# A change to a kernel

A Trainium2 kernel in raw Bass. Each change is traced through the code before it is run; then its result is given, and at the end why.

## The inputs

From the reference program:

~~~python
D_MODEL = 1024
BATCH = 1
SEQ = 1024
DEPTH = 1
DEC_BATCH = 8
DEC_SEQ = 16
PAST_LEN = 256
CHUNK = 64
N_META = 16
Q_BLOCK = 128
RWKV_HEAD_DIM = 64
RWKV_WIDTH = D_MODEL // 2
RWKV_HEADS = RWKV_WIDTH // RWKV_HEAD_DIM
DECAY_LORA = 64
AAA_LORA = 64
GATE_LORA = 128
DECAY_SCALE = 0.6065306597126334
V_HEAD = 64
MLA_WIDTH = D_MODEL - RWKV_WIDTH
MLA_HEADS = MLA_WIDTH // V_HEAD
Q_LORA = 384
KV_LORA = 256
QK_NOPE = 64
QK_ROPE = 32
ATTN_SCALE = (QK_NOPE + QK_ROPE) ** -0.5
ROPE_THETA = 10000.0
MIX_WIDTH = RWKV_WIDTH + MLA_WIDTH
C_RWKV = 3 * RWKV_WIDTH + DECAY_LORA + AAA_LORA + GATE_LORA
C_MLA = Q_LORA + KV_LORA + QK_ROPE
C_IN = C_RWKV + C_MLA
D_FF = 4 * D_MODEL
LN_EPS = 1e-5
RMS_EPS = 1e-6
GN_EPS = 64e-5
DEEPNORM_ALPHA = (2.0 * DEPTH) ** 0.25
DEEPNORM_BETA = (8.0 * DEPTH) ** -0.25
NEG_INF = -1e30
kernel_name = 'hymba_rwkv7_mla_streaming_encoder_step'
~~~

The reference program's inputs, by name, type and shape:

~~~text
x_prompt: float32 [1, 1024, 1024]
x_sample: float32 [8, 16, 1024]
cache_mla_latent: float32 [1, 8, 256, 256]
cache_mla_rope: float32 [1, 8, 256, 32]
state_rwkv: float32 [1, 8, 8, 64, 64]
state_shift: float32 [1, 8, 1, 1792]
meta_tokens: float32 [16, 1024]
ln_in_g: float32 [1024]
ln_in_b: float32 [1024]
w_in: float32 [1, 1024, 2464]
mu_shift: float32 [1, 1792]
w_decay_up: float32 [1, 64, 512]
decay_base: float32 [1, 512]
w_aaa_up: float32 [1, 64, 512]
aaa_base: float32 [1, 512]
w_gate_up: float32 [1, 128, 512]
k_k: float32 [1, 512]
k_a: float32 [1, 512]
r_k: float32 [1, 512]
gn_g: float32 [1, 512]
gn_b: float32 [1, 512]
q_norm_g: float32 [1, 384]
w_qb: float32 [1, 384, 768]
kv_norm_g: float32 [1, 256]
w_kvb: float32 [1, 256, 1024]
mla_out_g: float32 [1, 512]
w_out: float32 [1, 1024, 1024]
ln1_g: float32 [1, 1024]
ln1_b: float32 [1, 1024]
w_up: float32 [1, 1024, 4096]
w_down: float32 [1, 4096, 1024]
ln2_g: float32 [1, 1024]
ln2_b: float32 [1, 1024]
~~~

## The kernel

This version passes the check below. Parts that the changes do not touch are left out, as marked.

~~~python
from contextlib import ExitStack
import numpy as np
import concourse.bass as bass
from concourse import mybir
F32 = mybir.dt.float32
F32R = mybir.dt.float32r
I32 = mybir.dt.int32
ALU = mybir.AluOpType
ACT = mybir.ActivationFunctionType
X = mybir.AxisListType.X
P = 128
D = 1024
KD = D // P
META = 16
SEQ = 1024
# ... lines 16 to 18 left out
PROMPT = META + SEQ
TOKENS = PROMPT + SAMPLE
HEADS, HD = 8, 64
W = HEADS * HD
PAIRS = HEADS // 2
LORA = 64
C_RWKV = 3 * W + 2 * LORA + P
Q_LORA, KV_LORA, ROPE, NOPE = 384, 256, 32, 64
C_IN = C_RWKV + Q_LORA + KV_LORA + ROPE
QH = NOPE + ROPE
D_FF = 4 * D
ALPHA = 2.0 ** 0.25
LN_EPS, RMS_EPS, GN_EPS = 1e-5, 1e-6, 64e-5
DECAY = 0.6065306597126334
SCALE = QH ** -0.5
RSQRT_SEED = 0x5F3759DF
TILES = [(0, META)] + [(META + P * i, P) for i in range(SEQ // P + 1)]
# ... lines 36 to 51 left out
def rsqrt(dve, step, y, x, t):
    step(dve.tensor_scalar(t.bitcast(I32), x.bitcast(I32), 1, None, ALU.arith_shift_right))
    step(dve.tensor_scalar(y.bitcast(I32), t.bitcast(I32), -1.0, float(RSQRT_SEED), ALU.mult, ALU.add))
    for _ in range(3):
        step(dve.tensor_tensor(t, y, y, ALU.mult))
        step(dve.scalar_tensor_tensor(t, t, -0.5, x, ALU.mult, ALU.mult))
        step(dve.scalar_tensor_tensor(y, t, 1.5, y, ALU.add, ALU.mult))
# ... lines 59 to 65 left out
    for _ in range(times):
        pe.matmul(out, w, moving, start=True, stop=True)
def bcast(row, n=P):
    return row.rearrange("(a n) -> a n", a=1).broadcast_to([n, row.shape[-1]])
CH = C_IN // 8
# ... lines 71 to 73 left out
CS = CH // N_STRIP
# ... lines 75 to 92 left out
def phase_project(nc, io, M):
    with ExitStack() as ctx:
        def sb(name, shape, dt=F32):
            return ctx.enter_context(nc.sbuf_tensor(name, shape, dt))
        S = Semaphores(nc, io["semaphores"], "a_")
# ... lines 98 to 102 left out
        stats, mean, rstd, tmp = sb("a_st", [P, 2, 12]), sb("a_mv", [P, 2, 2]), sb("a_rs", [P, 2]), sb("a_t", [P, 2])
# ... lines 104 to 127 left out
        def _(sp):
# ... lines 129 to 135 left out
            def store_p(done, c, slot, w):
                t0, n = tokens(w)
                sp.wait_ge(S("p_drained"), done + 1)
                if w == META_W:
                    for g in range(N_STRIP):
                        cols = bass.ds(c * CH + CS * g, CS)
# ... lines 142 to 147 left out
            def pair(c, more):
                for half in range(2):
                    for m, w in enumerate(tiles_of(half, more)):
# ... lines 151 to 158 left out
                        if not more and (half, m) == (1, EARLY + 1):
                            for i in range(EARLY):
                                t0, n = TILES[i]
# ... lines 162 to 167 left out
            def load_shifted(i):
                t0, n = TILES[i]
# ... lines 170 to 207 left out
        def _(pool):
            pool.memset(zero[:, :], 0.0).then_inc(S("zero_set"), 1)
            for w in range(NW):
                t0, n = tokens(w)
# ... lines 212 to 216 left out
        def _(act):
# ... lines 218 to 260 left out
        def _(dve):
# ... lines 262 to 266 left out
            def moments(batch):
                w0, w1 = batch
                for w in range(w0, w1):
                    n, t = tokens(w)[1], w - w0
                    dve.wait_ge(S(f"x_landed{w % RING}"), 16 * (w // RING + 1))
                    step(dve.bn_stats(stats[0:n, t, 0:6], x[w % RING][0:n, 0:512]))
                    step(dve.bn_stats(stats[0:n, t, 6:12], x[w % RING][0:n, 512:1024]))
                    step(dve.bn_aggr(mean[0:n, t, 0:2], stats[0:n, t, 0:12]))
            def scales(batch):
                w0, w1 = batch
                n, m = max(tokens(w)[1] for w in range(w0, w1)), w1 - w0
                step(dve.tensor_scalar(mean[0:n, 0:m, 1], mean[0:n, 0:m, 1], LN_EPS, None, ALU.add))
                rsqrt(dve, step, rstd[0:n, 0:m], mean[0:n, 0:m, 1], tmp[0:n, 0:m])
# ... lines 280 to 329 left out
        def _(pe):
# ... lines 331 to 335 left out
            def turn(w):
                n = tokens(w)[1]
                pe.wait_ge(S("h_ready"), w + 1)
                for b in range(2):
                    if w >= 2:
                        wait_split(w - 2, b)
                    for k in range(4):
                        last = pe.transpose(pT[2 * (w % 2) + b][:, k, 0:n],
                                            x[w % RING][0:n, P * (4 * b + k):P * (4 * b + k + 1)], ident[0:n, 0:n])
                    last.then_inc(S("h_transposed"), 1)
# ... lines 346 to 389 left out
OUT_ORDER = (0, 1, 2, 3, 8, 4, 5, 6, 7)
N_TILE = len(OUT_ORDER)
SAMPLE_TILE = SEQ // P
CUT = SEQ // 2
SIDE_T = CUT + SAMPLE // 2
PIECE = SIDE_T // 2
KH = KD // 2
NF = D_FF // P
NJ = NF // 2
# ... lines 399 to 404 stand in the diff
COPIED = {1: "11", 6: "12", 7: "22", 4: "21"}
JOINED = {2: "11", 7: "22", 3: "12"}
STORES = 9
# ... lines 408 to 415 stand in the diff
        order += [(j, 6), (j, 5), (j, 7)]
        if j + 1 < NJ:
# ... lines 418 to 433 left out
        self.slot, self.after = {}, {}
# ... lines 435 to 472 left out
def phase_mlp(nc, io):
    with ExitStack() as ctx:
        U, G = UpPlan(), DownPlan()
        NQ = len(U.order)
        S = Semaphores(nc, io["semaphores"], "c_")
        ops = nc.dram_tensor("scratch_ops", (len(OPERAND), NJ, P, CUT), F32, kind="Internal").ap()
        sops = nc.dram_tensor("scratch_sample_ops", (NF, P, P), F32, kind="Internal").ap()
        op_row = {OPERAND[m]: i for i, m in enumerate(OPERAND)}
        def stack(into, name, shape, dt=F32):
            return into.enter_context(nc.sbuf_tensor(f"c_{name}", shape, dt))
# ... lines 483 to 488 stand in the diff
            with ExitStack() as o:
                wo_hi, wo_lo = stack(o, "wo_hi", [P, KD, D], F32R), stack(o, "wo_lo", [P, KD, D], F32R)
                with ExitStack() as head:
                    raw = [stack(head, f"raw{i}", [P, D]) for i in range(RAW)]
                HT = {n: stack(o, f"HT{n}", [P, KH, SIDE_T]) for n in ("11", "22", "21", "12")}
                mix = [stack(o, f"mix{i}", [P, D]) for i in range(3)]
                zT = {}
                for i in (1, 2, 3, 0):
                    zT[i] = [stack(o, f"zT{i}_{x}", [P, KD, P], F32R) for x in ("hi", "lo")]
# ... lines 498 to 504 stand in the diff
                h_sum = [stack(u, f"h_sum{i}", [P, CUT]) for i in range(3)]
                T3 = [stack(u, f"T3_{x}", [P, KH, SIDE_T], F32R) for x in ("hi", "lo")]
                T4 = [stack(u, f"T4_{x}", [P, KH, SIDE_T], F32R) for x in ("lo", "hi")][::-1]
                up_raw = [stack(u, f"up_raw{i}", [P, KD, P]) for i in range(4)]
                up_op = [[stack(u, f"up_op{i}_{x}", [P, KH, P], F32R) for x in ("hi", "lo")] for i in range(A_RING)]
                hid = [stack(u, f"hid{i}", [P, 4, SIDE_T]) for i in range(2)]
        with ExitStack() as d:
# ... lines 512 to 518 left out
            d_r_late = [stack(d, f"d_r{i}", [P, 512]) for i in range(4, DR_RING)]
            stack(d, "gap4", [P, 512])
            t2_raw = [stack(d, f"t2_raw{j}", [P, 512]) for j in range(NJ)]
            s_a = [[stack(d, f"s_a{i}_{x}", [P, P], F32R) for x in ("hi", "lo")] for i in range(2)]
            stack(d, "gap5", [P, 512])
            a_raw = [stack(d, f"a_raw{i}", [P, CUT]) for i in range(4)]
# ... lines 525 to 530 stand in the diff
        xD = [pS[s][:, h, :] for s in U.free_last for h in range(2)]
        yD = [pS[s][:, h, :] for s in U.busy_last for h in range(2)]
        w_up = io["w_up"][0].rearrange("(k p) n -> p k n", p=P)
        w_out, w_down = io["w_out"][0], io["w_down"][0]
        turns = []
        for i in range(4):
# ... lines 537 to 543 stand in the diff
        N_COPY = len(copy_no)
        LOW_UNITS = [k for k in turns if k[0] == "h1" and k[1] <= 4]
        side_no = {key: n + 1 for n, key in enumerate(LOW_UNITS)}
        N_SIDE = len(LOW_UNITS)
        def turned(kind, i, u):
            return turn_no[kind, i, u] + 1
        def places(i):
            T = OUT_ORDER[i]
            if T == SAMPLE_TILE:
                return [(0, slice(0, 64), slice(CUT, SIDE_T)), (1, slice(64, P), slice(CUT, SIDE_T))]
            return [(T // 4, slice(0, P), slice(P * (T % 4), P * (T % 4) + P))]
        def quarter(u, half):
            return f"{u + 1}{half + 1}"
# ... lines 557 to 562 left out
        def of(i):
            return res[i % RES_RING]
# ... lines 565 to 585 left out
        def _(sp):
            def load_mix(i):
                if i >= 3:
                    sp.wait_ge(S("turned"), turned("mix", i - 3, 1))
                T = OUT_ORDER[i]
                sp.dma_start(mix[i % 3][:, :], io["mix"][P * T:P * (T + 1), :]).then_inc(S(f"mix_landed{i % 3}"), 16)
# ... lines 592 to 595 left out
            def load_h(i):
                if i >= RES_RING:
                    sp.wait_ge(S("turned"), turned("h1", i - RES_RING, 1))
# ... lines 599 to 608 stand in the diff
                    sp.wait_ge(S("up_lo"), U.at[j - 2, 4 if f else 3] + 1)
                sp.dma_start(up_raw[raw_of(j, f)][:, :, :], w_up[:, :, P * (NJ * f + j):P * (NJ * f + j + 1)])\
                  .then_inc(S(f"up_landed{raw_of(j, f)}"), 16)
            def store_op(j, name, src):
                sp.dma_start(ops[op_row[name], j], src).then_inc(S(f"h_stored{j % 2}"), 16)
# ... lines 614 to 630 left out
            load_out(6)
            load_out(7)
# ... lines 633 to 662 stand in the diff
                m = DOWN_ORDER[i]
                if a >= 4:
# ... lines 665 to 667 left out
            def load_down_r(m, j, src):
# ... lines 669 to 676 left out
                sp.dma_start(d_r[r % DR_RING][:, :], src).then_inc(S(f"r_landed{r % DR_RING}"), 16)
# ... lines 678 to 701 left out
            for j in range(NJ):
# ... lines 703 to 716 left out
                if j == NJ - 2:
                    sp.wait_ge(S("up_lo"), NQ)
                    sp.wait_ge(S("u_done"), U.at[NJ - 1, 2] + 1)
# ... lines 720 to 730 left out
            sp.wait_ge(S("u_done"), NQ)
            for i in range(RES_RING):
                sp.wait_ge(S(f"h1_stored{i}"), 16 * len(range(i, N_TILE, RES_RING)))
# ... lines 734 to 739 stand in the diff
                        load_y((j - 7) // 2)
                    if m == 2 and j in (2, 4):
                        n = ("ln2_g", "ln2_b")[j // 4]
                        sp.dma_start(rows2[n][:, :], bcast(io[n])).then_inc(S(f"{n}_landed"), 16)
                    if m == 5 and j in (0, 2, 4, 6):
                        load_y(4 + j // 2)
                    if m == 5 and j == 12:
                        sp.wait_ge(S("y_ready"), 1)
                        sp.dma_start(y_rows(SAMPLE_TILE), y[SAMPLE_TILE][:, :]).then_inc(S("y_stored"), 16)
            for n, T in enumerate((4, 5, 6, 7, 0, 1, 2, 3)):
                sp.wait_ge(S("y_ready"), n + 2)
                sp.dma_start(y_rows(T), y[T][:, :]).then_inc(S("y_stored"), 16)
# ... lines 752 to 781 stand in the diff
                pool.wait_ge(S("w_summed"), 4 * j + 1)
                pool.wait_ge(S("up_lo"), U.at[j, 1] + 1)
                pool.tensor_tensor(w_sum[1][:, :, :], w_sum[0][:, :, :], first[:, 0:KH, :], ALU.subtract)\
                    .then_inc(S("w_summed"), 1)
                pool.tensor_tensor(second[:, 0:KH, :], first[:, 0:KH, :], second[:, 0:KH, :], ALU.subtract)\
# ... lines 787 to 791 left out
            def h_sums(j):
# ... lines 793 to 798 left out
                pool.tensor_tensor(h_sum[1][:, :], h_sum[0][:, :], c["11"], ALU.subtract).then_inc(S("h_summed"), 1)
                pool.tensor_tensor(c["12"], c["11"], c["12"], ALU.subtract).then_inc(S("h_summed"), 1)
# ... lines 801 to 814 stand in the diff
                    w_sums(j + 2)
                h_sums(j)
            for m in (1, 6, 7, 4):
                for j in range(NJ):
                    if m == 1:
# ... lines 820 to 830 stand in the diff
                        pool.wait_ge(S("t_summed"), G.summed(6, j))
                        x, t = d_r[r % DR_RING][:, :], t2_raw[j][:, :]
                        pool.tensor_tensor(x, t if m == 7 else x, x if m == 7 else t, ALU.subtract).then_inc(S("t_summed"), 1)
        @block.scalar
        def _(act):
# ... lines 836 to 838 left out
            def mix_high(i):
                for u in range(2):
                    act.wait_ge(S("turned"), turned("mix", i, u))
                    if i >= 4:
                        act.wait_ge(S("out_summed"), i - 3)
                    q = turn_no["mix", i, u]
                    act.activation(zT[i % 4][0][:, KH * u:KH * u + KH, :], pU[q % 2].rearrange("p (k n) -> p k n", k=KH),
                                   ACT.Copy).then_inc(S("zT_hi"), 1)
            def h1_copies(i):
# ... lines 848 to 859 stand in the diff
                    act.wait_ge(S(f"up_landed{raw_of(j, 0)}"), 16 * (j // 2 + 1))
                elif m == 4:
                    act.wait_ge(S(f"up_landed{raw_of(j, 1)}"), 16 * (j // 2 + 1))
                else:
                    act.wait_ge(S("w_summed"), w_sum_no(j, m))
                if q >= A_RING:
                    act.wait_ge(S("u_done"), q - A_RING + 1)
                act.activation(up_op[q % A_RING][0][:, :, :], up_source(q), ACT.Copy).then_inc(S("up_hi"), 1)
            def copy_out(q):
# ... lines 869 to 873 left out
                elif m == 1:
                    for i in ((1, 2), (3, 0))[j]:
                        act.wait_ge(S(f"h1_stored{i}"), 16 * len(range(i, N_TILE, RES_RING)))
                act.wait_ge(S("u_done"), q + 1)
                act.activation(hid[j % 2][:, QUADRANT[COPIED[m]], :].rearrange("p (h n) -> p h n", h=2),
                               pS[U.slot[j, m]][:, :, 0:PIECE], ACT.Copy).then_inc(S("copied"), 1)
            def high(dst, src, cols, done):
                act.activation(dst[0][:, :, cols], src[:, :, cols], ACT.Copy).then_inc(S(done), 1)
# ... lines 882 to 887 left out
            for kind, t in TURN_AT.values():
                if kind == "mix":
# ... lines 890 to 917 stand in the diff
            copy_out(2)
            act.wait_ge(S("T3_summed"), 5)
            act.wait_ge(S("T1_lo"), 2)
            act.wait_ge(S("T2_summed"), 2)
            high(T3, HT["12"], slice(0, SIDE_T), "T3_hi")
            def down_a_high(a):
# ... lines 924 to 926 left out
                else:
                    act.wait_ge(S("u_done"), U.at[NJ - 1, 2 if a < 2 else 5] + 1)
# ... lines 929 to 978 left out
        def _(dve):
# ... lines 980 to 984 left out
            def mix_low(i):
                for u in range(2):
                    dve.wait_ge(S("zT_hi"), split_no["mix", i, u])
                    ks = slice(KH * u, KH * u + KH)
                    dve.tensor_tensor(zT[i % 4][1][:, ks, :], pU[turn_no["mix", i, u] % 2].rearrange("p (k n) -> p k n", k=KH),
                                      zT[i % 4][0][:, ks, :].bitcast(F32), ALU.subtract).then_inc(S("zT_lo"), 1)
            def side_low(i):
                cols = places(i)[0][2]
                for u in range(2):
                    dve.wait_ge(S("side_hi"), side_no["h1", i, u])
                    dve.wait_ge(S("h1_copied"), copy_no["h1", i, u])
                    hi, lo = (B11, B21)[u]
                    dve.tensor_tensor(lo[:, :, cols], HT[quarter(u, 0)][:, :, cols], hi[:, :, cols].bitcast(F32), ALU.subtract)\
                       .then_inc(S("side_lo"), 1)
            def residual(i):
                dve.wait_ge(S(f"h_landed{i % RES_RING}"), 16 * (i // RES_RING + 1))
                dve.wait_ge(S("out_summed"), i + 1)
                for half in range(2):
                    x = of(i)[:, 512 * half:512 * half + 512]
                    dve.scalar_tensor_tensor(x, x, ALPHA, pY[2 * (i % 3) + half], ALU.mult, ALU.add).then_inc(S("h1_summed"), 1)
            def moments(x, t):
                step(dve.bn_stats(stats[:, t, 0:6], x[:, 0:512]))
# ... lines 1007 to 1014 stand in the diff
                step(dve.scalar_tensor_tensor(x, x, mean[:, t, 0:1], g, ALU.subtract, ALU.mult))
                dve.scalar_tensor_tensor(x, x, rstd[:, t:t + 1], b, ALU.mult, ALU.add).then_inc(S(done), 1)
            def h1(i):
                dve.wait_ge(S("h1_summed"), 2 * i + 2)
# ... lines 1019 to 1031 stand in the diff
                dve.tensor_tensor(lo[:, :, :], up_source(q), hi[:, :, :].bitcast(F32), ALU.subtract).then_inc(S("up_lo"), 1)
            def low(dst, src, cols, name, count):
                dve.wait_ge(S(f"{name}_hi"), count)
                dve.tensor_tensor(dst[1][:, :, cols], src[:, :, cols], dst[0][:, :, cols].bitcast(F32), ALU.subtract)\
                   .then_inc(S(f"{name}_lo"), 1)
            def second_sum(cols, count):
                dve.wait_ge(S("T1_summed"), 4 if count == 1 else 5)
                dve.wait_ge(S("T3_summed"), 4 if count == 1 else 5)
                dve.wait_ge(S("B22_lo"), count)
                dve.tensor_tensor(HT["22"][:, :, cols], HT["22"][:, :, cols], HT["11"][:, :, cols], ALU.subtract)\
                   .then_inc(S("T2_summed"), 1)
# ... lines 1043 to 1045 left out
            def join(q):
                j, m = U.order[q]
                if m in JOINED:
# ... lines 1049 to 1052 left out
                    dve.wait_ge(S("u_done"), q + 1)
# ... lines 1054 to 1068 left out
            for i in range(3):
                dve.wait_ge(S("h1_summed"), 2 * i + 2)
                moments(of(i), i)
                if i == 1:
                    mix_low(4)
            scales(0, 3)
            for i in range(3):
                normalise(of(i)[:, :], i, "h1_normed")
# ... lines 1077 to 1118 stand in the diff
                dve.tensor_tensor(lo[:, :], a_raw[a % 4][:, :], hi[:, :].bitcast(F32), ALU.subtract).then_inc(S("da_lo"), 1)
            def down_b_low(m, j, x=0):
                b = G.op_no[m, j, x]
                dve.wait_ge(S("db_hi"), b + 1)
                hi, lo = d_b[b % DB_RING]
                dve.tensor_tensor(lo[:, :], down_raw(m, j, x), hi[:, :].bitcast(F32), ALU.subtract).then_inc(S("db_lo"), 1)
            def sample_low(m, j):
# ... lines 1126 to 1128 left out
                dve.tensor_tensor(lo[:, :], s_raw[k % 2][:, :], hi[:, :].bitcast(F32), ALU.subtract).then_inc(S("s_lo"), 1)
# ... lines 1130 to 1132 left out
                for x in range(WIDE.get(m, 1)):
                    down_b_low(m, j, x)
            def half_of(T, n):
# ... lines 1136 to 1142 stand in the diff
                dve.wait_ge(S("posted"), G.posted[first])
                dve.tensor_tensor(x, x, bank, ALU.add).then_inc(S("posted"), 1)
# ... lines 1145 to 1212 left out
            scales(0, 4)
            for T in range(4):
                finish(y[T][:, :], T, g2, b2, "y_ready")
        @block.tensor
        def _(pe):
            def turn(kind, i, units=(0, 1)):
# ... lines 1219 to 1228 stand in the diff
                        before = turns[q - 2]
                        if before[0] == "mix":
                            pe.wait_ge(S("zT_lo"), split_no[before])
                        else:
                            pe.wait_ge(S("h1_copied"), copy_no[before])
                    src = of(i) if kind == "h1" else mix[i % 3]
                    for k in range(KH):
                        c = P * (KH * u + k)
                        last = pe.transpose(pU[q % 2][:, P * k:P * (k + 1)], src[:, c:c + P], ident[:, :])
                    last.then_inc(S("turned"), 1)
            def out_rows(i, k, free=None):
                hi, lo = zT[i % 4]
                for half in range(2):
                    if free:
                        pe.wait_ge(S("h1_summed"), free + half + 1)
                    n = slice(512 * half, 512 * half + 512)
                    for a, (x, w) in enumerate(((hi, wo_hi), (hi, wo_lo), (lo, wo_hi))):
                        last = pe.matmul(pY[2 * (i % 3) + half], x[:, k, :], w[:, k, n],
                                         start=k == 0 and a == 0, stop=k == KD - 1 and a == 2, skip_group_check=True)
                if k == KD - 1:
                    last.then_inc(S("out_summed"), 1)
            def out_tile(i):
                pe.wait_ge(S("zT_lo"), split_no["mix", i, 1])
                for k in range(KD):
# ... lines 1253 to 1259 stand in the diff
                    if U.after[j, m]:
                        name, count = U.after[j, m]
                        pe.wait_ge(S(name), count)
                    elif q < 3:
                        pe.wait_ge(S("h1_summed"), 2 * (7 + q))
                    else:
                        pe.wait_ge(S("h1_copied"), N_COPY)
                elif m == 3:
                    pe.wait_ge(S("joined"), U.joined[j, 7])
                else:
                    pe.wait_ge(S("copied"), U.copied[j, {6: 1, 7: 6, 4: 7}[m]])
                if q < 9:
# ... lines 1272 to 1278 stand in the diff
                        pe.wait_ge(S("B22_lo"), 2)
# ... lines 1280 to 1290 stand in the diff
                turn("mix", i)
                spin(pe, pY[5][:, 0:P], ident[:, :], ident[:, :], 3)
            pe.wait_ge(S("zT_lo"), split_no["mix", 2, 1])
            for k in range(KD - 2):
# ... lines 1295 to 1298 left out
            pe.wait_ge(S("wo_lo"), KD)
            for i in range(3):
                for k in (KD - 2, KD - 1):
                    out_rows(i, k)
            for i in range(3, N_TILE):
# ... lines 1304 to 1314 stand in the diff
                m = DOWN_ORDER[i]
                bank = (xD if m in (1, 6, 7, 4) else yD)[p]
# ... lines 1317 to 1387 left out
HALF = -0.5 * DECAY
# ... lines 1389 to 1396 left out
        self.S, self.banks, self.tag, self.number = S, banks, tag, {}
# ... lines 1398 to 1458 left out
def schedule(vector=False, scalar=False):
    prepare = [["shift", "norm"], ["turn_latent"], ["lora", "turn_lora", "key_squares"],
               ["key_norm", "lora_up"], ["decay", "keys", "latent_keys"], ["products", "latent_rest"]]
    if vector:
        prepare = [[], ["norm"], ["shift"], [], ["key_norm", "keys", "latent_keys"], ["products", "latent_rest"]]
# ... lines 1464 to 1505 left out
def phase_mix_prompt(nc, io, M):
    with ExitStack() as ctx:
        def sb(name, shape, dt=F32):
            return ctx.enter_context(nc.sbuf_tensor(name, shape, dt))
        def psum(name, shape):
            return ctx.enter_context(nc.psum_tensor(name, shape, F32))
        S = Semaphores(nc, io["semaphores"], "b_")
# ... lines 1513 to 1517 left out
        td, tmp = sb("b_td", [P, W]), sb("b_tmp", [P, W])
# ... lines 1519 to 1547 left out
        O = psum("b_O", [P, PAIRS, P])
# ... lines 1549 to 1570 left out
        def four(bank, n, rows=None):
# ... lines 1572 to 1583 left out
        def _(pe):
# ... lines 1585 to 1619 left out
            for step, i, v in schedule():
                t0, n = TILES[i]
                p_, V = pr[i % 2], pr[i % 2][0:n, 2 * W:3 * W]
                a, kt = a_[i % 2], kt_[i % 2]
                def turns(name, pieces):
# ... lines 1625 to 1751 left out
                if step == "scan_sa":
                    bank_sa, bank = J.fill(pe, (i, "SA", v)), J.fill(pe, (i, "S", v))
                    for h in range(HEADS):
                        cols = slice(HD * h, HD * h + HD)
# ... lines 1756 to 1765 left out
                if step == "scan_s":
                    J.wait_taken(pe, (i, "SA", v))
                    bank = J.banks[J.number[(i, "S", v)] % len(J.banks)]
                    for h in range(HEADS):
                        cols = slice(HD * h, HD * h + HD)
# ... lines 1771 to 1838 left out
        def _(sp):
            def load(i):
                t0, n = TILES[i]
# ... lines 1842 to 1858 left out
            def store_mix(i):
                t0, n = TILES[i]
# ... lines 1861 to 1870 left out
            for i in range(NP):
                t0, n = TILES[i]
# ... lines 1873 to 1899 left out
        def _(pool):
            step = Steps(pool, S("pool_step"))
            for s, i, v in schedule():
                t0, n = TILES[i]
# ... lines 1904 to 1970 left out
        def _(act):
            for s, i, v in schedule(scalar=True):
                t0, n = TILES[i]
# ... lines 1974 to 1984 left out
                if s == "turn_latent":
# ... lines 1986 to 1988 left out
                    src = bank[NOPE:QH, 2 * n:3 * n].unsqueeze(1).to_broadcast([ROPE, HEADS, n])
# ... lines 1990 to 2019 left out
                if s == "decay":
# ... lines 2021 to 2027 left out
                    J.taken(act.activation(w_inv[0:n, :], bank[0:n, :], ACT.Exp, scale=-HALF,
                                           bias=M["cvec"][0:n, inv:inv + 1]), (i, "inc"))
                    bank = J.take(act, (i, "ex"))
                    J.taken(act.activation(w_ex[0:n, :], bank[0:n, :], ACT.Exp, scale=HALF,
                                           bias=M["cvec"][0:n, ex:ex + 1]), (i, "ex"))
                    bank = J.take(act, (i, "total"))
                    to, m = (wl, 2) if i < NP else (M["wl"], DEC_B)
                    J.taken(act.activation(to[:, :, :], bank[:, 0:PAIRS * m].rearrange("p (g c) -> p g c", g=PAIRS), ACT.Exp,
                                           scale=HALF, bias=M["cvec"][:, col:col + 1]), (i, "total"))
# ... lines 2037 to 2117 left out
        def _(dve):
            step = Steps(dve, S("dve_step"))
            dve.memset(laT[LORA:LORA + 1, :, :], 1.0).then_inc(S("ones_set"), 1)
            for s, i, v in schedule(vector=True):
                t0, n = TILES[i]
# ... lines 2123 to 2188 left out
                if s == "latent_keys":
                    bank = J.take(dve, (i, "kn"))
                    for g in range(2):
                        src = bank[NOPE * g:NOPE * g + NOPE, 0:4 * n].rearrange("p (k n) -> p k n", k=PAIRS)
# ... lines 2193 to 2207 left out
                if s in ("grams", "grams_q"):
                    for name, dst, mask in ((("XC", XC, up_c), ("A", IA, low_c)) if s == "grams" else (("QP", QP, eq_c),)):
                        for g in range(2):
# ... lines 2211 to 2215 left out
                            if name == "A":
                                src, to = heads(bank[0:n, 0:256])[:, :, 0:m], dst[0:n, g:HEADS:2, 0:m]
                                over = mask.bitcast(I32)[0:n, 0:m].unsqueeze(1).to_broadcast([n, PAIRS, m])
                            else:
                                src = bank[0:n, :].rearrange("p (x k d) -> p x k d", x=2, k=PAIRS)[:, :, :, 0:m]
# ... lines 2221 to 2301 left out
SIDE = 2 * DEC_T
N_SIDE = P // SIDE
# ... lines 2304 to 2330 left out
def phase_mix_sample(nc, io, M):
    with ExitStack() as ctx:
        def sb(name, shape, dt=F32):
            return ctx.enter_context(nc.sbuf_tensor(name, shape, dt))
        def psum(name, shape):
            return ctx.enter_context(nc.psum_tensor(name, shape, F32))
        S = Semaphores(nc, io["semaphores"], "s_")
        B, T = DEC_B, DEC_T
        pr, table = M["pr"], M["table"]
        ctxT = sb("s_ctxT", [P, 2, HEADS, B, T])
        td, tmp = sb("s_td", [P, W]), M["zr"]
# ... lines 2342 to 2373 left out
        _, _, t8, _, mu8, v8, rs8, _ = (stat[:, 8 * m:8 * m + 8] for m in range(8))
# ... lines 2375 to 2384 left out
        t0 = PROMPT
# ... lines 2386 to 2392 left out
        def quarter(j):
            return slice(SIDE * j, SIDE * j + SIDE)
        def squares(bank, x=0, n=HEADS):
            return bank[:, SIDE * n * x:SIDE * n * (x + 1)].rearrange("p (h c) -> p h c", c=SIDE)
        def four(bank, rows=P):
# ... lines 2398 to 2859 left out
def build(nc, io):
# ... lines 2861 to 2865 left out
    with ExitStack() as ctx:
        def sb(name, shape, dt=F32):
            return ctx.enter_context(nc.sbuf_tensor(name, shape, dt))
# ... lines 2869 to 2890 left out
    io = {n: nc.dram_tensor(n, a.shape, F32, kind="ExternalInput").ap() for n, a in arrays.items()}
# ... lines 2892 to 2898 left out
~~~

## The check

Each version is built for the chip and then run in the instruction-level simulator with its race detector on. The run must end, and the outputs must be finite and agree with the reference within bounds. A version can fail by a data race, a semaphore race, a deadlock, NaN or inf, wrong values, a read of memory that it has not written, or a refusal by the build. The simulator fills memory that was never written with NaN and refuses most reads of bytes that still belong to an earlier tile.

## Change 1, to the kernel above

~~~diff
--- before.py
+++ after.py
@@ -399,6 +399,7 @@
 RAW = 4
 A_RING = 7
 RES_RING = 4
+PREPARE_AT = (6, 8, 10, 12, 14)
 EARLY_COLS, LATE_COLS = slice(0, 384), slice(384, SIDE_T)
 OPERAND = {1: "11", 2: "12", 3: "S4", 4: "22", 5: "S1", 6: "S2", 7: "S3"}
 QUADRANT = {"11": 0, "12": 1, "21": 2, "22": 3}
@@ -408,8 +409,9 @@
 DOWN_ORDER = (1, 2, 6, 5, 7, 4, 3)
 WIDE = {1: 2, 6: 3}
 DA_RING, DB_RING, DR_RING = 4, 9, 8
-TURN_AT = {(3, 3): ("mix", 4), (4, 3): ("mix", 5), (4, 7): ("h1", 0), (5, 3): ("mix", 6), (5, 7): ("h1", 1), (6, 1): ("h1", 2),
-           (6, 3): ("mix", 7), (6, 5): ("h1", 3), (6, 7): ("h1", 4), (7, 3): ("mix", 8), (7, 7): ("h1", 5), (8, 3): ("h1", 6)}
+TURN_AT = {(3, 3): ("mix", 4), (4, 3): ("mix", 5), (4, 5): ("h1", 0), (4, 7): ("h1", 1), (5, 1): ("h1", 2), (5, 3): ("mix", 6),
+           (5, 6): ("h1", 3), (6, 1): ("h1", 4), (6, 3): ("mix", 7), (6, 6): ("h1", 5), (7, 3): ("mix", 8), (7, 6): ("h1", 6),
+           (8, 6): ("h1", 7)}
 def up_order():
     order = [(0, 1), (0, 2), (1, 1), (1, 2), (0, 6), (0, 5), (0, 7), (0, 3), (0, 4)]
     for j in range(1, NJ):
@@ -483,6 +485,7 @@
         ident = stack(ctx, "ident", [P, P])
         stats, tmp = stack(ctx, "st", [P, N_TILE, 12]), stack(ctx, "t", [P, N_TILE])
         mean, rstd = stack(ctx, "mv", [P, N_TILE, 2]), stack(ctx, "rs", [P, N_TILE])
+        half, columns = stack(ctx, "hv", [P, 1]), {n: stack(ctx, f"{n}T", [P, KD]) for n in ("ln1_g", "ln1_b")}
         s_raw = [stack(ctx, f"s_raw{i}", [P, P]) for i in range(2)]
         with ExitStack() as below:
             B11, B21 = ([stack(below, f"{n}_{x}", [P, KH, SIDE_T], F32R) for x in ("hi", "lo")] for n in ("B11", "B21"))
@@ -498,7 +501,6 @@
                 res = {i: stack(o, f"res{i}", [P, D]) for i in (1, 2)}
                 stack(o, "gap", [P, 256])
                 res.update({i: stack(o, f"res{i}", [P, D]) for i in (3, 0)})
-                rows1 = {n: stack(o, f"{n}", [P, D]) for n in ("ln1_g", "ln1_b")}
             with ExitStack() as u:
                 B22, T1, T2 = ([stack(u, f"{n}_{x}", [P, KH, SIDE_T], F32R) for x in ("hi", "lo")] for n in ("B22", "T1", "T2"))
                 w_sum = [stack(u, f"w_sum{i}", [P, KH, P]) for i in range(2)]
@@ -525,6 +527,7 @@
             d_r = [stack(d, f"d_r{i}", [P, 512]) for i in range(4)] + d_r_late
             y = [stack(d, f"y{i}", [P, D]) for i in range(N_TILE)]
             rows2 = {n: stack(d, f"{n}", [P, D]) for n in ("ln2_g", "ln2_b")}
+            rows1 = {n: stack(d, f"{n}", [P, D]) for n in ("ln1_g", "ln1_b")}
         B = {1: B11, 2: B21, 3: B22, 4: T4, 5: T1, 6: T2, 7: T3}
         pS = [ctx.enter_context(nc.psum_tensor(f"c_p{i}", [P, 2, 512], F32)) for i in range(4)]
         pY, pU = [pS[i // 2][:, i % 2, :] for i in range(6)], [pS[3][:, i, :] for i in range(2)]
@@ -537,7 +540,7 @@
             turns += [("mix", i, u) for u in range(2)]
         for kind, i in TURN_AT.values():
             turns += [(kind, i, u) for u in range(2)]
-        turns += [("h1", i, u) for i in (7, 8) for u in range(2)]
+        turns += [("h1", 8, u) for u in range(2)]
         turn_no = {key: q for q, key in enumerate(turns)}
         split_no = {key: n + 1 for n, key in enumerate(k for k in turns if k[0] == "mix")}
         copy_no = {key: n + 1 for n, key in enumerate(k for k in turns if k[0] == "h1")}
@@ -599,10 +602,7 @@
                     sp.wait_ge(S(f"h1_stored{i % RES_RING}"), 16 * (i // RES_RING))
                 sp.dma_start(of(i)[:, :], h_rows(OUT_ORDER[i])).then_inc(S(f"h_landed{i % RES_RING}"), 16)
             def store_h1(i):
-                if i < 7:
-                    sp.wait_ge(S("h1_ready"), i + 1)
-                else:
-                    sp.wait_ge(S("h1_last"), i - 6)
+                sp.wait_ge(S("h1_normed"), i + 1)
                 sp.dma_start(h_rows(OUT_ORDER[i]), of(i)[:, :]).then_inc(S(f"h1_stored{i % RES_RING}"), 16)
             def load_up(j, f):
                 if j >= 2:
@@ -633,30 +633,31 @@
             load_h(1)
             load_h(2)
             for n in ("ln1_g", "ln1_b"):
-                sp.dma_start(rows1[n][:, :], bcast(io[n])).then_inc(S(f"{n}_landed"), 16)
+                sp.dma_start(columns[n][:, :], io[n].rearrange("(k p) -> p k", p=P)).then_inc(S(f"{n}_landed"), 16)
             load_h(3)
             for i in (4, 5, 6, 7):
                 load_mix(i)
             store_h1(0)
             load_mix(8)
             load_h(4)
-            sp.wait_ge(S("turned"), turned("mix", 6, 1))
-            load_up(0, 0)
             store_h1(1)
             store_h1(2)
             load_h(5)
             load_h(6)
             store_h1(3)
-            sp.wait_ge(S("turned"), turned("mix", 7, 1))
-            load_up(0, 1)
+            sp.wait_ge(S("turned"), turned("mix", 6, 1))
+            load_up(0, 0)
             load_h(7)
             store_h1(4)
             load_h(8)
+            sp.wait_ge(S("turned"), turned("mix", 7, 1))
+            load_up(0, 1)
+            store_h1(5)
             sp.wait_ge(S("turned"), turned("mix", 8, 1))
             load_up(1, 0)
             sp.wait_ge(S("out_summed"), 6)
             load_up(1, 1)
-            for i in (5, 6, 7, 8):
+            for i in (6, 7, 8):
                 store_h1(i)
             def load_down_a(i, j):
                 a = NJ * i + j
@@ -734,6 +735,9 @@
             for i, m in enumerate(DOWN_ORDER):
                 for j in range(4 if i == 0 else 0, NJ):
                     load_step(i, j)
+                    if m == 1 and j == 4:
+                        for n in ("ln1_g", "ln1_b"):
+                            sp.dma_start(rows1[n][:, :], bcast(io[n])).then_inc(S(f"{n}_landed"), 16)
                     if m == 1 and j == 5:
                         load_y(SAMPLE_TILE)
                     if m == 1 and j in (7, 9, 11, 13):
@@ -752,30 +756,22 @@
             sp.wait_ge(S("y_stored"), 16 * N_TILE)
         @block.gpsimd
         def _(pool):
-            def h1(i):
-                if i == 0:
-                    pool.wait_ge(S("ln1_g_landed"), 16)
-                    pool.wait_ge(S("ln1_b_landed"), 16)
-                pool.wait_ge(S("h1_normed"), i + 1)
-                x = of(i)[:, :]
-                pool.tensor_tensor(x, x, rows1["ln1_g"][:, :], ALU.mult).then_inc(S("h1_scaled"), 1)
-                pool.wait_ge(S("h1_scaled"), i + 1)
-                pool.tensor_tensor(x, x, rows1["ln1_b"][:, :], ALU.add).then_inc(S("h1_ready"), 1)
-            def differences(i):
-                cols = places(i)[-1][2]
-                pool.wait_ge(S("h1_copied"), copy_no["h1", i, 1])
-                pool.wait_ge(S("side_lo"), N_SIDE)
-                pool.tensor_tensor(HT["11"][:, :, cols], HT["12"][:, :, cols], HT["11"][:, :, cols], ALU.subtract)\
-                    .then_inc(S("T1_summed"), 1)
-                pool.wait_ge(S("T1_summed"), i - 3)
-                pool.tensor_tensor(HT["12"][:, :, cols], HT["22"][:, :, cols], HT["12"][:, :, cols], ALU.subtract)\
-                    .then_inc(S("T3_summed"), 1)
+            def prepare(n, T):
+                if n == 0:
+                    pool.wait_ge(S("ln1_g_landed"), 32)
+                    pool.wait_ge(S("ln1_b_landed"), 32)
+                pool.wait_ge(S(f"y_landed{T}"), 16)
+                x = y[T][:, :]
+                pool.tensor_tensor(x, x, rows1["ln1_g"][:, :], ALU.mult).then_inc(S("y_scaled"), 1)
+                pool.wait_ge(S("y_scaled"), n + 1)
+                pool.tensor_tensor(x, x, rows1["ln1_b"][:, :], ALU.add).then_inc(S("y_prepared"), 1)
             def w_sums(j):
                 first, second = up_raw[raw_of(j, 0)], up_raw[raw_of(j, 1)]
                 for f in range(2):
                     pool.wait_ge(S(f"up_landed{raw_of(j, f)}"), 16 * (j // 2 + 1))
                 if j == 0:
                     pool.wait_ge(S("out_summed"), N_TILE)
+                    pool.wait_ge(S("h1_normed"), N_TILE)
                 else:
                     pool.wait_ge(S("up_lo"), U.at[j - 1, 5] + 1)
                 pool.tensor_tensor(w_sum[0][:, :, :], second[:, 0:KH, :], second[:, KH:KD, :], ALU.add).then_inc(S("w_summed"), 1)
@@ -801,14 +797,7 @@
                 pool.wait_ge(S("h_summed"), 4 * j + 2)
                 pool.wait_ge(S("squared"), U.squared[j, "21"])
                 pool.tensor_tensor(h_sum[2][:, :], c["21"], h_sum[1][:, :], ALU.subtract).then_inc(S("h_summed"), 1)
-            for i in range(7):
-                h1(i)
-            for i in range(4, 8):
-                differences(i)
             w_sums(0)
-            differences(8)
-            pool.wait_ge(S("T2_summed"), 2)
-            pool.tensor_tensor(HT["21"][:, :, :], HT["21"][:, :, :], HT["22"][:, :, :], ALU.subtract).then_inc(S("T4_summed"), 1)
             w_sums(1)
             for j in range(NJ):
                 if j + 2 < NJ:
@@ -820,11 +809,16 @@
                         pool.wait_ge(S("db_lo"), G.op_no[1, j, 1] + 1)
                         pool.tensor_tensor(t1_raw[j][:, :], down_raw(1, j, 1), t1_raw[j][:, :], ALU.subtract)\
                             .then_inc(S("t_summed"), 1)
+                        if j in PREPARE_AT:
+                            prepare(PREPARE_AT.index(j), (SAMPLE_TILE, 0, 1, 2, 3)[PREPARE_AT.index(j)])
                     if m == 6:
                         pool.wait_ge(S("db_lo"), G.op_no[6, j, 0] + 1)
                         pool.wait_ge(S("t_summed"), G.summed(1, j))
                         pool.tensor_tensor(t2_raw[j][:, :], t2_raw[j][:, :], t1_raw[j][:, :], ALU.subtract)\
                             .then_inc(S("t_summed"), 1)
+                        if j == NJ - 1:
+                            for T in range(4, 8):
+                                prepare(T + 1, T)
                     if m in (7, 4):
                         r = G.load_no[m, j, 0]
                         pool.wait_ge(S(f"r_landed{r % DR_RING}"), 16 * (r // DR_RING + 1))
@@ -848,12 +842,21 @@
                 for u in range(2):
                     act.wait_ge(S("turned"), turned("h1", i, u))
                     bank = pU[turn_no["h1", i, u] % 2].rearrange("p (k n) -> p k n", k=KH)
+                    if i == 0 and u == 0:
+                        act.wait_ge(S("ln1_g_landed"), 16)
+                        act.wait_ge(S("ln1_b_landed"), 16)
+                    for k in range(KH):
+                        c = slice(KH * u + k, KH * u + k + 1)
+                        for half, src, cols in places(i):
+                            last = act.activation(HT[quarter(u, half)][:, k, cols], bank[:, k, src], ACT.Identity,
+                                                  scale=columns["ln1_g"][:, c], bias=columns["ln1_b"][:, c])
+                    last.then_inc(S("h1_copied"), 1)
+                for u in range(2):
                     for half, src, cols in places(i):
                         if half == 0:
-                            act.activation((B11, B21)[u][0][:, :, cols], bank[:, :, src], ACT.Copy).then_inc(S("side_hi"), 1)
-                    for half, src, cols in places(i):
-                        last = act.activation(HT[quarter(u, half)][:, :, cols], bank[:, :, src], ACT.Copy)
-                    last.then_inc(S("h1_copied"), 1)
+                            act.wait_ge(S("h1_copied"), copy_no["h1", i, u])
+                            act.activation((B11, B21)[u][0][:, :, cols], HT[quarter(u, 0)][:, :, cols], ACT.Copy)\
+                               .then_inc(S("side_hi"), 1)
             def up_high(q):
                 j, m = U.order[q]
                 if m in (1, 2):
@@ -890,28 +893,27 @@
                     mix_high(t)
                 else:
                     h1_copies(t)
-                if (kind, t) == ("h1", 5):
+                if (kind, t) == ("h1", 6):
                     act.wait_ge(S("out_summed"), 7)
                     for q in range(3):
                         up_high(q)
-            act.wait_ge(S("out_summed"), 8)
-            up_high(3)
-            h1_copies(7)
+                    act.wait_ge(S("out_summed"), 8)
+                    up_high(3)
             act.wait_ge(S("out_summed"), N_TILE)
             act.wait_ge(S("h1_copied"), copy_no["h1", 7, 1])
             high(B22, HT["22"], EARLY_COLS, "B22_hi")
+            h1_copies(8)
             act.wait_ge(S("T1_summed"), 4)
             high(T1, HT["11"], EARLY_COLS, "T1_hi")
+            act.wait_ge(S("T2_summed"), 1)
+            high(T2, HT["22"], EARLY_COLS, "T2_hi")
             up_high(4)
-            h1_copies(8)
             act.wait_ge(S("h1_copied"), N_COPY)
             high(B22, HT["22"], LATE_COLS, "B22_hi")
-            act.wait_ge(S("T2_summed"), 1)
-            high(T2, HT["22"], EARLY_COLS, "T2_hi")
+            act.wait_ge(S("T1_summed"), 5)
+            high(T1, HT["11"], LATE_COLS, "T1_hi")
             act.wait_ge(S("T2_summed"), 2)
             high(T2, HT["22"], LATE_COLS, "T2_hi")
-            act.wait_ge(S("T1_summed"), 5)
-            high(T1, HT["11"], LATE_COLS, "T1_hi")
             up_high(5)
             up_high(6)
             copy_out(0)
@@ -1007,8 +1009,16 @@
                 step(dve.bn_stats(stats[:, t, 6:12], x[:, 512:1024]))
                 step(dve.bn_aggr(mean[:, t, 0:2], stats[:, t, 0:12]))
             def scales(t0, t1):
-                step(dve.tensor_scalar(mean[:, t0:t1, 1], mean[:, t0:t1, 1], LN_EPS, None, ALU.add))
-                rsqrt(dve, step, rstd[:, t0:t1], mean[:, t0:t1, 1], tmp[:, t0:t1])
+                v, r, t = mean[:, t0:t1, 1], rstd[:, t0:t1], tmp[:, t0:t1]
+                step(dve.tensor_scalar(v, v, LN_EPS, None, ALU.add))
+                if t1 > t0 + 1:
+                    rsqrt(dve, step, r, v, t)
+                    return
+                step(dve.tensor_scalar(half[:, :], v, -0.5, None, ALU.mult))
+                step(dve.tensor_scalar(r.bitcast(I32), v.bitcast(I32), -0.5, float(RSQRT_SEED), ALU.mult, ALU.add))
+                for _ in range(3):
+                    step(dve.scalar_tensor_tensor(t, half[:, :], r, r, ALU.mult, ALU.mult))
+                    step(dve.scalar_tensor_tensor(r, t, 1.5, r, ALU.add, ALU.mult))
             def normalise(x, t, done):
                 dve.tensor_scalar(x, x, mean[:, t, 0:1], rstd[:, t:t + 1], ALU.subtract, ALU.mult).then_inc(S(done), 1)
             def finish(x, t, g, b, done):
@@ -1019,13 +1029,15 @@
                 moments(of(i), i)
                 scales(i, i + 1)
                 normalise(of(i)[:, :], i, "h1_normed")
-            def h1_last(i):
-                dve.wait_ge(S("h1_summed"), 2 * i + 2)
-                moments(of(i), i)
-                scales(i, i + 1)
-                dve.wait_ge(S("ln1_g_landed"), 16)
-                dve.wait_ge(S("ln1_b_landed"), 16)
-                finish(of(i)[:, :], i, rows1["ln1_g"][:, :], rows1["ln1_b"][:, :], "h1_last")
+            def differences(i):
+                cols = places(i)[-1][2]
+                dve.wait_ge(S("h1_copied"), copy_no["h1", i, 1])
+                dve.wait_ge(S("side_lo"), N_SIDE)
+                dve.tensor_tensor(HT["11"][:, :, cols], HT["12"][:, :, cols], HT["11"][:, :, cols], ALU.subtract)\
+                   .then_inc(S("T1_summed"), 1)
+                dve.wait_ge(S("T1_summed"), i - 3)
+                dve.tensor_tensor(HT["12"][:, :, cols], HT["22"][:, :, cols], HT["12"][:, :, cols], ALU.subtract)\
+                   .then_inc(S("T3_summed"), 1)
             def up_low(q):
                 dve.wait_ge(S("up_hi"), q + 1)
                 hi, lo = up_op[q % A_RING]
@@ -1077,42 +1089,48 @@
             mix_low(5)
             residual(3)
             h1(3)
+            mix_low(6)
             side_low(0)
-            mix_low(6)
+            side_low(1)
             residual(4)
             h1(4)
-            side_low(1)
             side_low(2)
-            mix_low(7)
             residual(5)
             h1(5)
+            mix_low(7)
             side_low(3)
             residual(6)
+            h1(6)
+            mix_low(8)
             side_low(4)
-            mix_low(8)
-            h1(6)
+            differences(4)
+            differences(5)
             residual(7)
-            h1_last(7)
+            h1(7)
             for q in range(4):
                 up_low(q)
+            differences(6)
             residual(8)
-            h1_last(8)
-            up_low(4)
+            h1(8)
+            differences(7)
             whole = slice(0, SIDE_T)
             low(B22, HT["22"], EARLY_COLS, "B22", 1)
             second_sum(EARLY_COLS, 1)
+            up_low(4)
+            low(T2, HT["22"], EARLY_COLS, "T2", 1)
+            low(T1, HT["11"], EARLY_COLS, "T1", 1)
+            differences(8)
             low(B22, HT["22"], LATE_COLS, "B22", 2)
             second_sum(LATE_COLS, 2)
-            low(T2, HT["22"], EARLY_COLS, "T2", 1)
+            low(T1, HT["11"], LATE_COLS, "T1", 2)
             low(T2, HT["22"], LATE_COLS, "T2", 2)
-            low(T1, HT["11"], EARLY_COLS, "T1", 1)
-            low(T1, HT["11"], LATE_COLS, "T1", 2)
             up_low(5)
             up_low(6)
             join(1)
-            dve.wait_ge(S("T4_summed"), 1)
             dve.wait_ge(S("T2_lo"), 2)
+            dve.wait_ge(S("T2_summed"), 2)
             low(T3, HT["12"], whole, "T3", 1)
+            dve.tensor_tensor(HT["21"][:, :, :], HT["21"][:, :, :], HT["22"][:, :, :], ALU.subtract).then_inc(S("T4_summed"), 1)
             def down_a_low(a):
                 dve.wait_ge(S("da_hi"), a + 1)
                 hi, lo = d_a[a % DA_RING]
@@ -1136,7 +1154,7 @@
                 return y[T][:, 512 * n:512 * n + 512]
             def begin(T, n, bank):
                 x = half_of(T, n)
-                dve.wait_ge(S(f"y_landed{T}"), 16)
+                dve.wait_ge(S("y_prepared"), (T + 1) % N_TILE + 1)
                 dve.scalar_tensor_tensor(x, x, ALPHA, bank, ALU.mult, ALU.add).then_inc(S("posted"), 1)
             def add_to(T, n, bank, first):
                 x = half_of(T, n)
@@ -1219,10 +1237,7 @@
                 for u in units:
                     q = turn_no[kind, i, u]
                     if kind == "h1":
-                        if i < 7:
-                            pe.wait_ge(S("h1_ready"), i + 1)
-                        else:
-                            pe.wait_ge(S("h1_last"), i - 6)
+                        pe.wait_ge(S("h1_normed"), i + 1)
                     elif u == 0:
                         pe.wait_ge(S(f"mix_landed{i % 3}"), 16 * (i // 3 + 1))
                     if q >= 2:
@@ -1253,7 +1268,7 @@
                     out_rows(i, k, free=2 * (i - 3) if k == 0 and i > 3 else None)
                     if (i, k) in TURN_AT:
                         turn(*TURN_AT[i, k])
-            def product(q):
+            def product(q, hs=(0, 1)):
                 j, m = U.order[q]
                 pe.wait_ge(S("up_lo"), q + 1)
                 if m in (1, 2, 5):
@@ -1272,7 +1287,7 @@
                     if m in (1, 2):
                         pe.wait_ge(S("side_lo"), N_SIDE)
                     elif m in (6, 5):
-                        pe.wait_ge(S("T2_lo" if m == 6 else "T1_lo"), 2)
+                        pe.wait_ge(S("T2_lo" if m == 6 else "T1_lo"), 1 if hs == (0,) else 2)
                     elif m in (7, 4):
                         pe.wait_ge(S("T3_lo" if m == 7 else "T4_lo"), 1)
                     else:
@@ -1280,11 +1295,12 @@
                 hi, lo = up_op[q % A_RING]
                 for k in range(KH):
                     for a, (w, x) in enumerate(((hi, B[m][0]), (hi, B[m][1]), (lo, B[m][0]))):
-                        for h in range(2):
+                        for h in hs:
                             last = pe.matmul(pS[U.slot[j, m]][:, h, 0:PIECE], w[:, k, :], x[:, k, PIECE * h:PIECE * h + PIECE],
                                              start=m in (1, 2, 5) and k == 0 and a == 0, stop=k == KH - 1 and a == 2,
                                              skip_group_check=True)
-                last.then_inc(S("u_done"), 1)
+                if 1 in hs:
+                    last.then_inc(S("u_done"), 1)
             pe.wait_ge(S("ident_landed"), 16)
             spin(pe, pY[5][:, 0:P], ident[:, :], ident[:, :], 4)
             for i in range(3):
@@ -1304,11 +1320,15 @@
                 if i == 3:
                     pe.wait_ge(S("h1_summed"), 2)
                 out_tile(i)
-            turn("h1", 7)
-            for q in range(3):
+            for q in range(2):
                 product(q)
             turn("h1", 8)
-            for q in range(3, NQ - 2):
+            for q in (2, 3):
+                product(q)
+            for h in range(2):
+                product(4, (h,))
+                product(5, (h,))
+            for q in range(6, NQ - 2):
                 product(q)
             def down(i, j, p):
                 a, b = NJ * i + j, G.op_no[DOWN_ORDER[i], j, 2 if DOWN_ORDER[i] == 6 else 0]
~~~

### Trace

1. The diff, in order.
 - Constants: adds `PREPARE_AT`; `TURN_AT` brings the h1 turns forward and adds `(8, 6): ("h1", 7)`.
 - SBUF: adds `half` [P,1] and `columns` [P,8] twice; `rows1` (2 x 4 KiB) moves from stack `o` to the end of `d`.
 - SP: stores wait on `h1_normed`; `columns` load first, `rows1` loads at m 1, j 4 on the same semaphores; loads are reordered.
 - Pool: loses `h1`, `differences` and the `HT["21"]` subtraction; gains `prepare(n, T)` on `y[T]`.
 - ACT: `h1_copies` applies gain and bias per k; the side copies now read HT; the high copies are reordered.
 - DVE: new one-column `scales`; gains `differences` and the `HT["21"]` subtraction; reordered; `begin` waits on `y_prepared`.
 - PE: `product(q, hs)` splits products 4 and 5 by half.

2. `ln1_g_landed`: can the two loads be confused? `columns` raises it to 16 and `rows1` to 32. ACT waits for 16 and Pool for 32, and the second load is issued in the down phase, long after. The columns "(k p) -> p k" give partition p, column k the gain of feature 128k+p. After a transpose the partition is p within block KH*u+k, so slice `c` matches.

3. `y_prepared`: Pool calls `prepare` with n = 0 for tile 8, 1 to 4 for tiles 0 to 3, and 5 to 8 for tiles 4 to 7. `begin` waits for `(T + 1) % 9 + 1`: T=8 gives 1, T=0 gives 2, T=3 gives 5, T=7 gives 9. They agree. DRAM holds the normalised rows without gain and bias, so `prepare` supplies them. The in-place multiply and add are separated by `y_scaled` n+1.

4. New `scales` with one column: `half` = -0.5v, then t = half·r·r, r = (t+1.5)·r, each under `step`. The seed, bits times -0.5 plus the constant, is the old shift in effect. The inner `for half` loops lie in other functions, so the name is not shadowed.

5. Can the turn order hang? (5,6) h1 3 takes the bank of mix 6 and waits for `zT_lo`; DVE runs `mix_low(6)` before `residual(4)`. (6,6) h1 5 needs `h1_normed` 6 and mix 7 split; DVE has `h1(5)`, then `mix_low(7)`, before `residual(6)`. (7,6) h1 6 follows `h1(6)` and `mix_low(8)`. (8,6) h1 7 needs `h1(7)`; DVE first runs `differences(4)` and `(5)`, which need the copies of h1 4 and 5 from turns (6,1) and (6,6). Every wait looks backward.

6. Products 4 and 5: PIECE is 576/2 = 288, inside EARLY_COLS 0:384, so half 0 needs only `T2_lo` or `T1_lo` at 1. Half 1 waits for 2. `u_done` rises only with half 1, first for 4 and then for 5. `product(5, (0,))` waits for `up_lo` 6; `up_low(5)` follows the late T1 and T2 lows, which ACT can reach without product 4. This closes.

7. Space under `o` and `u`, both above B11 and B21. In `o`: wo_hi and wo_lo 2 x 32 = 64 KiB, then HT in the order "11", "22", "21", "12", each 4·576·4 = 9216 bytes. `raw` is in `head`, closed before HT. In `u`: B22, T1 and T2 take 6 x 9 = 54 KiB, `w_sum` 4, `h_sum` 6, together 64 KiB. So `T3_hi` begins exactly at HT["11"], `T3_lo` at HT["22"], `T4_lo` at HT["21"], `T4_hi` at HT["12"]. Who reads HT["22"] last is therefore critical to `T3_lo`.

8. Old order: Pool waited for `T2_summed` 2 and computed HT["21"] - HT["22"] raising `T4_summed`; DVE ran `dve.wait_ge(S("T4_summed"), 1)` before `low(T3, HT["12"], whole, "T3", 1)`. That wait kept HT["22"] alive until the subtraction had read it.

9. New order on DVE: `dve.wait_ge(S("T2_lo"), 2)`, `dve.wait_ge(S("T2_summed"), 2)`, `low(T3, ...)`, and then `dve.tensor_tensor(HT["21"][:, :, :], HT["21"][:, :, :], HT["22"][:, :, :], ALU.subtract)`. Does `low(T3)` write the bytes the next line reads? `low` writes `dst[1]`, which is `T3_lo`, over `whole` 0:576, all 9216 bytes per partition of HT["22"]. The subtraction follows at once with HT["22"] as an input.

10. Is there a wait between them? `low` ends in `.then_inc(S("T3_lo"), 1)`, and nothing on DVE waits for `T3_lo` before the subtraction. The Trainium skill's VectorE page says the DRAIN does not make a same-engine read-after-write safe, with stale tail columns measured when no semaphore stands between. So the write to `T3_lo` and the read of HT["22"] touch the same bytes with nothing ordering them. The code elsewhere puts a wait even between same-engine neighbours, as `differences` does with `T1_summed`. If the order were taken as program order, HT["21"] would lose `T3_lo` instead of HT["22"], and on a chip the T4 operand would be finite and wrong.

11. Remaining places. `rows1` in `d` adds 8 KiB there, while lines 512 to 518 are left out, so that total cannot be formed; what its bytes overlay, and the last use of `hid`, is likewise not decided by printed lines. `T3_hi` over HT["11"] is guarded on ACT by `T1_lo` 2 and `T2_summed` 2. ACT's side copies wait for `h1_copied` before reading HT.

12. Weighing: the overlay in step 7 follows from printed sizes, and the missing wait holds on every schedule. The race detector should meet the pair `T3_lo` write and HT["22"] read while running, ahead of any comparison of outputs. The forecast is a data race.

Verdict before the run: it fails with a data race (chance of passing: 4 in 100).

### Result

The version was refused by the build.

~~~text
ValueError: Your last dimension for ln1_g ap.ap=[[1, 128], [128, 8]] isn't contiguous! This results in O(n) DMAs for 1 element each. Fix or silence with `dma_start(..., allow_slow_non_contiguous=True)` or `with nc.allow_non_contiguous_dma(reason=...)`, which add [1, 1] padding
  line 2894, in build: cleared(phase_mlp)
  line 2883, in cleared: run(nc, io, *args)
  line 588, in phase_mlp: @block.sync
  line 636, in _: sp.dma_start(columns[n][:, :], io[n].rearrange("(k p) -> p k", p=P)).then_inc(S(f"{n}_landed"), 16)
~~~

## Trying a fix

The message refuses the DMA at line 636. `io[n].rearrange("(k p) -> p k", p=P)` views the 1024 gains as `[[1, 128], [128, 8]]`: partitions step by 1, while the last dimension takes 8 elements 128 apart. Each run is thus one element, which change 1 introduced when it replaced the row broadcast by `columns`. The numbers belong to `ln1_g`; `ln1_b` goes through the same line. A repair that reads whole runs must still give partition p the value 128k+p in column k. Eight contiguous rows of 128 per vector, turned once by PE, supply that without silencing the check. `pY[0]` is free once tile 0 is summed, before tile 3 starts there. Steps 7 to 9 also hold: `T3_lo` overwrites `HT["22"]` before the `HT["21"]` subtraction reads it, so that order is mended too.

~~~diff
--- before.py
+++ after.py
@@ -502,4 +502,5 @@
                 stack(o, "gap", [P, 256])
                 res.update({i: stack(o, f"res{i}", [P, D]) for i in (3, 0)})
+                ln1_rows = stack(o, "ln1_rows", [2 * KD, P])
             with ExitStack() as u:
                 B22, T1, T2 = ([stack(u, f"{n}_{x}", [P, KH, SIDE_T], F32R) for x in ("hi", "lo")] for n in ("B22", "T1", "T2"))
@@ -634,5 +635,6 @@
             load_h(2)
             for n in ("ln1_g", "ln1_b"):
-                sp.dma_start(columns[n][:, :], io[n].rearrange("(k p) -> p k", p=P)).then_inc(S(f"{n}_landed"), 16)
+                r = KD * ("ln1_g", "ln1_b").index(n)
+                sp.dma_start(ln1_rows[r:r + KD, :], io[n].rearrange("(k p) -> k p", p=P)).then_inc(S(f"{n}_landed"), 16)
             load_h(3)
             for i in (4, 5, 6, 7):
@@ -844,6 +846,5 @@
                     bank = pU[turn_no["h1", i, u] % 2].rearrange("p (k n) -> p k n", k=KH)
                     if i == 0 and u == 0:
-                        act.wait_ge(S("ln1_g_landed"), 16)
-                        act.wait_ge(S("ln1_b_landed"), 16)
+                        act.wait_ge(S("columns"), 3)
                     for k in range(KH):
                         c = slice(KH * u + k, KH * u + k + 1)
@@ -1079,4 +1080,7 @@
             for i in range(3):
                 residual(i)
+            dve.wait_ge(S("columns"), 1)
+            dve.tensor_copy(columns["ln1_g"][:, :], pY[0][:, 0:KD]).then_inc(S("columns"), 1)
+            dve.tensor_copy(columns["ln1_b"][:, :], pY[0][:, KD:2 * KD]).then_inc(S("columns"), 1)
             for i in range(3):
                 dve.wait_ge(S("h1_summed"), 2 * i + 2)
@@ -1130,6 +1134,7 @@
             dve.wait_ge(S("T2_lo"), 2)
             dve.wait_ge(S("T2_summed"), 2)
+            dve.tensor_tensor(HT["21"][:, :, :], HT["21"][:, :, :], HT["22"][:, :, :], ALU.subtract).then_inc(S("T4_summed"), 1)
+            dve.wait_ge(S("T4_summed"), 1)
             low(T3, HT["12"], whole, "T3", 1)
-            dve.tensor_tensor(HT["21"][:, :, :], HT["21"][:, :, :], HT["22"][:, :, :], ALU.subtract).then_inc(S("T4_summed"), 1)
             def down_a_low(a):
                 dve.wait_ge(S("da_hi"), a + 1)
@@ -1320,4 +1325,8 @@
                 if i == 3:
                     pe.wait_ge(S("h1_summed"), 2)
+                    pe.wait_ge(S("ln1_g_landed"), 16)
+                    pe.wait_ge(S("ln1_b_landed"), 16)
+                    pe.transpose(pY[0][:, 0:2 * KD], ln1_rows[:, :], ident[0:2 * KD, 0:2 * KD]).then_inc(S("columns"), 1)
+                    pe.wait_ge(S("columns"), 3)
                 out_tile(i)
             for q in range(2):
~~~

Both vectors now arrive as contiguous runs of 128. PE raises `columns` to 1, DVE's two copies bring it to 3, and PE and ACT wait for 3, so `pY[0]` is not reused early. The row tile takes 512 bytes of the 8 KiB that `rows1` left in `o`. Likely the left-out DVE lines hold the first three residuals, so no cycle forms. The moved subtraction closes the overlay. The size of `d`, its overlays and the reordered waits remain the main risks. Chance of passing: 66 in 100.

The patched version passed the check.

The run confirms that the patched version builds and passes; it was not run on a chip. The contiguous load and PE turn cure the refused access and keep the gain and bias columns. PE now waits for two DVE copies before tile 3, and `low(T3, ...)` waits for the subtraction again, as it did before the change. The place of the first three residuals did not have to be guessed: the patch's own context lines print `for i in range(3):` and `residual(i)` directly ahead of the added `dve.wait_ge(S("columns"), 1)`. No run tested the reordering alone, so its need rests on the printed sizes and order.

## Why change 1 failed

The rule that decides is the builder's, stated in the message: in a raw Bass kernel like this one, a last dimension of a DMA's access pattern that takes more than one element at a step larger than 1 isn't contiguous, and the DMA is refused unless the check is silenced with `allow_slow_non_contiguous=True` or `nc.allow_non_contiguous_dma`. The Trainium skill's page on DMA gives the ground for it, as a strided last dim lowers to one descriptor per element. Before the change, `bcast(io[n])` read the same vectors as whole rows.

The printed lines show a second fault, which the refused build never reached: a tile laid over another may be written only after the last read of the old bytes. Before the change, the wait for `T4_summed` 1 ahead of `low(T3, ...)` gave that order. No run showed how its loss would have failed.

On a chip. The build refuses this version, so no program exists and nothing reaches a chip.

The trace in hindsight. Step 2 is where it went wrong. It took up the `columns` load, quoted "(k p) -> p k", and checked only the semaphore counts and which feature lands in which partition and column. It assumed that the DMA would be accepted and never wrote out steps and counts. The `bcast(io[n])` loads, which the change moves to the down phase, keep a contiguous row, so the contrast stood in the diff.

Steps 7 to 9 hold by the printed sizes and order, and the patched version reorders exactly those lines. Step 12 ranked that fault first, though a build refusal comes before any run, so its forecast of a data race was never tested.

Step 5's "Every wait looks backward" claims more than the turns it tested.

To carry over. When a change moves data by DMA through a rearranged view, write out the step and count per dimension; where the last dimension counts more than one element and its step is larger than 1, the builder refuses it by default in a raw Bass kernel like this one, however right the mapping is.
